# A change to a kernel

A Trainium2 kernel in raw Bass. Each change is traced through the code before it is run; then its result is given, and at the end why.

## The inputs

From the reference program:

~~~python
D_MODEL = 1024
BATCH = 1
SEQ = 128
DEPTH = 1
DEC_BATCH = 1
DEC_SEQ = 512
PAST_LEN = 128
GRID_W = 64
D_SSM = D_MODEL // 2
SSM_CH = 16
N_SSM_GROUPS = D_SSM // SSM_CH
SSM_STATE = 64
D_CONV = D_MODEL // 2
CONV_HEADS = 8
CONV_WIDTH = 3
D_MIX = D_SSM + D_CONV
D_IN = D_SSM + 3 * D_CONV
N_MOD = 6
PEER_HEADS = 8
PEER_NKEYS = 128
PEER_TOPK = 16
PEER_DQ = D_MODEL // 4
N_EXPERTS = PEER_NKEYS ** 2
TOKEN_BLOCK = 128
EPS = 1e-6
kernel_name = "hybrid_s5_shortconv_peer_diffusion_step"
~~~

The reference program's inputs, by name, type and shape:

~~~text
x_prompt: float32 [1, 128, 1024]
x_sample: float32 [1, 512, 1024]
state_ssm_re: float32 [1, 1, 2, 32, 64]
state_ssm_im: float32 [1, 1, 2, 32, 64]
c: float32 [1, 1024]
c_ctx: float32 [1024]
w_mod: float32 [1, 1024, 6144]
b_mod: float32 [1, 6144]
norm1_g: float32 [1, 1024]
norm2_g: float32 [1, 1024]
w_in: float32 [1, 1024, 2048]
lam_re: float32 [1, 2, 32, 64]
lam_im: float32 [1, 2, 32, 64]
log_dt: float32 [1, 2, 32]
b_re: float32 [1, 2, 32, 64, 16]
b_im: float32 [1, 2, 32, 64, 16]
c_re: float32 [1, 2, 32, 16, 64]
c_im: float32 [1, 2, 32, 16, 64]
d_skip: float32 [1, 512]
w_glu: float32 [1, 512, 512]
b_glu: float32 [1, 512]
conv_w: float32 [1, 3, 512]
conv_b: float32 [1, 512]
out_norm_g: float32 [1, 1024]
w_out: float32 [1, 1024, 1024]
w_query: float32 [1, 1024, 2048]
sub_keys: float32 [1, 2, 128, 128]
expert_u: float32 [1, 16384, 1024]
expert_v: float32 [1, 16384, 1024]
final_norm_g: float32 [1024]
~~~

## The kernel

This version passes the check below. Parts that the changes do not touch are left out, as marked.

~~~python
from contextlib import ExitStack
import concourse.bass as bass
from concourse import mybir
F32 = mybir.dt.float32
U32 = mybir.dt.uint32
I32 = mybir.dt.int32
ALU = mybir.AluOpType
ACT = mybir.ActivationFunctionType
AX = mybir.AxisListType
P = 128
D = 1024
KD = D // P
CTX = 128
LAT = 512
T = CTX + LAT
NBLK = T // P
ROW_W = 64
DS = D // 2
DC = D // 2
KS = DS // P
# ... lines 21 to 25 left out
NCC = CTX // Q
NCL = LAT // Q
NCH = NCC + NCL
NQ = 2 * NPAIR
NLAG = 2 * Q - 1
NMOD = 6
NMT = NMOD * KD
MCH = 2
HEADS = 8
TOPK = 16
# ... lines 36 to 41 stand in the diff
PI_IN = 3.1415925
C1 = 6.28125
C2 = 0.0019350051879882812
C3 = TWO_PI - C1 - C2
COL_BMOD = 0
COL_N1 = COL_BMOD + NMT
COL_N2 = COL_N1 + KD
COL_NF = COL_N2 + KD
# ... lines 50 to 54 left out
class Chain:
    def __init__(self, eng, sem, base=0):
        self.eng, self.sem, self.n, self.base = eng, sem, 0, base
    def __call__(self, *instructions, hold=False):
        for ins in instructions:
            self.n += 1
            ins.then_inc(self.sem, 1)
        self.eng.wait_ge(self.sem, self.n + self.base)
        if hold:
            self.eng.nop(nofuse=True)
def build(nc, xT, condT, cols, w_mod, w_u, w_tiles, w_o, ssm, bc, dskip, skT, w_query, table, y_out, st_out, kfull):
    ctx = ExitStack()
    with ctx:
        def sb(name, shape, dt=F32):
            return ctx.enter_context(nc.sbuf_tensor(name, shape, dt))
        def sem(name):
            return ctx.enter_context(nc.semaphore(name))
        bank = [ctx.enter_context(nc.psum_tensor(f"bank{i}", [P, 512], F32)) for i in range(8)]
        hT_r = sb("hT_r", [P, KD * T])
        x_r = sb("x_r", [P, KD * T])
        mix_r = sb("mix_r", [P, KD * T])
        r1 = sb("r1", [P, 17408])
        r2 = sb("r2", [P, 17408])
        hT = hT_r[:, :].rearrange("p (k t) -> p k t", k=KD)
# ... lines 79 to 86 left out
        cc_t = mix_r[:, 0:T]
        pr_t = mix_r[:, T:2 * T]
        cv_t = mix_r[:, 2 * T:3 * T]
        BPT = r1[:, 0:8192].rearrange("p (q r n) -> p q r n", q=NQ, r=2)
        CP = r1[:, 8192:17408].rearrange("p (r q j c) -> p r q j c", r=2, q=NQ, j=Q + 1)
        M = r1[:, 0:4096].rearrange("p (g x) -> p g x", g=NG)
        Hb = r1[:, 4096:4096 + NCH * 2 * NPAIR].rearrange("p (c r q) -> p c r q", c=NCH, r=2)
        wm = r2[:, 0:4096].rearrange("p (a k m) -> p a k m", a=2, k=KD)
        gT = r2[:, 0:KS * T].rearrange("p (k t) -> p k t", k=KS)
# ... lines 96 to 106 left out
        wo = r1[:, 0:8192].rearrange("p (m k c) -> p m k c", m=KD, k=KD)
        rs = r2[:, 15360:15360 + T]
        rs2 = r1[:, 16384:16384 + T]
        sq = [r2[:, 16000:16000 + T], r2[:, 16640:16640 + T]]
        sq2 = [r1[:, 8192:8192 + T], r1[:, 8192 + T:8192 + 2 * T]]
        rows = r1[:, 0:SLOTS * 2 * D].rearrange("p (s x) -> p s x", s=SLOTS)
        wq = r2[:, 0:KD * 2048].rearrange("p (k m) -> p k m", k=KD)
# ... lines 114 to 140 stand in the diff
        cond = sb("cond", [P, KD, 2])
        modT = sb("modT", [P, NMT, 2])
        modrow = sb("modrow", [64, MCH * P])
        gs = sb("gs", [P, KD, 2])
        ssmv = sb("ssmv", [P, 5, NQ])
        sv = sb("sv", [P, 12, NQ])
        kint = sb("kint", [P, NQ], I32)
        AR = sb("AR", [P, 2, NQ])
        AI = sb("AI", [P, 2, NQ])
        fin = sb("fin", [P, 2, NQ])
        scan_a = sb("scan_a", [P, 2, NQ])
        scan_b = sb("scan_b", [P, 2, NQ])
        sk = sb("sk", [P, 2, NKEY])
        eps_c = sb("eps_c", [P, 1])
        frs = sb("frs", [P, P])
        small = sb("small", [P, 4])
        i16 = sb("i16", [P, 2, TOPK], U32)
        pos = sb("pos", [P, TOPK], U32)
        ab = sb("ab", [P, TOPK, 2], U32)
        gidx = sb("gidx", [P, 2, TOPK], U32)
# ... lines 161 to 174 left out
        row_in = [sem(f"row_in{i}") for i in range(SLOTS)]
# ... lines 176 to 196 left out
        xs_ready = sem("xs_ready")
        h_ready = sem("h_ready")
# ... lines 199 to 216 left out
        y_ev = sem("y_ev")
        y_gelu = sem("y_gelu")
        gt_mm = sem("gt_mm")
        gt_ev = sem("gt_ev")
        glu_sig = sem("glu_sig")
        glu_ev = sem("glu_ev")
        mix_ready = sem("mix_ready")
# ... lines 224 to 242 stand in the diff
        x2_ready = sem("x2_ready")
        fsq_ready = sem("fsq_ready")
        fs_mm = sem("fs_mm")
        frt = sem("frt")
        out_ready = sem("out_ready")
        out_dma = sem("out_dma")
        fin_seq = sem("fin_seq")
# ... lines 250 to 253 left out
        assert NM2 % KS == 0 and NM_BODY == 4
        MOD_AT = [None, 0, 2]
        NCONV = 3 * KS
        CP_POOL = 20
        SQ_CONV, SQ_SSM, SQ_2 = KD, KD + KS, KD + 2 * KS
        RT_CONV, RT_SSM, RT_2 = 1, 1 + KS, 2 + KS
        XS_CONV, XS_SSM, XS_2 = KD, KD + KS, KD + KS + 1
# ... lines 261 to 268 stand in the diff
            CW = MCH * P
            sp.dma_start(cond[:, :, :], condT).then_inc(ld_cond, 16)
            sp.dma_start(colv[:, :], cols).then_inc(ld_cond, 16)
            sp.dma_start(ssmv[:, :, :], ssm).then_inc(ld_ssm, 16)
            sp.dma_start(bcs, bc).then_inc(ld_ssm, 16)
            for n in range(2):
                sp.dma_start(wm[:, n, :, :], w_mod_v[:, :, n * CW:(n + 1) * CW]).then_inc(wm_in[n], 16)
            sp.dma_start(hT, xT).then_inc(ld_x, 16)
# ... lines 277 to 306 left out
            for k in range(2, 6):
                sp.dma_start(wq[:, k, :], w_query[:, k, :]).then_inc(ld_wq, 16)
            sp.wait_ge(z_mm, NCONV + KS)
            sp.wait_ge(mix_ready, KS)
            for k in (6, 7):
                sp.dma_start(wq[:, k, :], w_query[:, k, :]).then_inc(ld_wq, 16)
            sp.wait_ge(glu_ev, KS)
            for k in (0, 1):
                sp.dma_start(wq[:, k, :], w_query[:, k, :]).then_inc(ld_wq, 16)
            for b in range(NBLK):
                sp.wait_ge(out_ready, b + 1)
                sp.dma_start(y_out[:, :, b * P:(b + 1) * P], peer.rearrange("p (k t) -> p k t", k=KD)).then_inc(out_dma, 16)
            sp.wait_ge(out_dma, 16 * NBLK)
# ... lines 320 to 322 left out
        def _(pe):
            mm = nc.tensor.matmul
# ... lines 325 to 347 left out
            def add_squares(first, k, count, w, s, b0, b1):
                pe.wait_ge(sq_ready, first + k + 1)
                mm(bank[b0][:, :], w[:, :], s[(first + k) % 2][:, CTX:T], start=(k == 0), stop=(k == count - 1))
                mm(bank[b1][:, 0:CTX], w[:, :], s[(first + k) % 2][:, 0:CTX], start=(k == 0), stop=(k == count - 1)).then_inc(sq_used, 1)
# ... lines 352 to 369 left out
            for s in range(0, Q, 2):
                if s >= 4:
                    pe.wait_ge(u_ev, s - 2)
                for k in range(KD):
                    if s == 0:
                        pe.wait_ge(h_ready, k + 1)
# ... lines 376 to 443 left out
            for g4 in range(NG // 4):
# ... lines 445 to 447 left out
                for j in range(4):
# ... lines 449 to 453 left out
                    for r in range(2):
                        mm(out, HH[rows_a, :, r, 0, pr], CP[rows_a, r, pr, 1:Q + 1, :].rearrange("p j c -> p (j c)"),
                           start=False, stop=False)
                        last = mm(out, Hb[rows_a, :, r, pr], CP[rows_a, r, NPAIR + pr, 0:Q, :].rearrange("p j c -> p (j c)"),
# ... lines 458 to 465 left out
            for n in range(2 * KS):
# ... lines 467 to 470 left out
                for j in range(4):
                    last = nc.tensor.transpose(bank[2 + n % 2][:, j * NCH:(j + 1) * NCH],
                                               Y[:, 4 * th + j, cb_ * P:(cb_ + 1) * P], ident[0:NCH, 0:NCH])
# ... lines 474 to 480 left out
            for m in range(KS):
                add_squares(SQ_SSM, m, KS, ones, sq2, 4, 5)
            def out_part(m, first, ks):
                for k in ks:
                    mm(bank[m % 2][:, :], wo[:, m, k, :], mix[:, k, CTX:T], start=first and k == ks[0], stop=not first and k == ks[-1])
                for k in ks:
                    last = mm(bank[2 + m % 2][:, 0:CTX], wo[:, m, k, :], mix[:, k, 0:CTX],
# ... lines 488 to 496 left out
            for m in range(KD):
                if m >= 2:
                    pe.wait_ge(x1_ready, 2 * (m - 1))
                    out_part(m, True, conv_half)
                out_part(m, False, ssm_half).then_inc(z_mm, 1)
                if m >= 1:
                    add_squares(SQ_2, m - 1, KD, ones, sq2, 4, 5)
            add_squares(SQ_2, KD - 1, KD, ones, sq2, 4, 5)
            def query(t):
# ... lines 506 to 553 stand in the diff
            pe.wait_ge(ld_wq, 16 * KD)
# ... lines 555 to 587 stand in the diff
        def _(act):
            A = nc.scalar.activation
            link = Chain(act, act_seq)
            act.wait_ge(ld_cond, 32)
            A(cond[:, :, :], cond[:, :, :], ACT.Silu).then_inc(silu_done, 1)
            act.wait_ge(ld_ssm, 32)
            A(sv[:, 0, :], ssmv[:, 2, :], ACT.Exp).then_inc(ssm_act, 1)
            act.wait_ge(ssm_dve, 1)
            A(sv[:, 3, :], sv[:, 1, :], ACT.Exp).then_inc(ssm_act, 1)
            act.wait_ge(ssm_dve, 2)
            A(sv[:, 6, :], sv[:, 4, :], ACT.Sin).then_inc(ssm_act, 1)
            A(sv[:, 7, :], sv[:, 5, :], ACT.Sin).then_inc(ssm_act, 1)
# ... lines 600 to 603 left out
            def mod_rows(chunk, a):
                act.wait_ge(mod_mm, chunk + 1)
                row = slice(32 * a, 32 * a + 2)
                A(modrow[row, :], bank[6 + a][row, 0:MCH * P], ACT.Copy).then_inc(mod_row, 1)
            def mod_take(chunk, a):
                act.wait_ge(mod_tr, chunk + 1)
                for m in range(MCH):
                    at = chunk * MCH + m
                    last = A(modT[:, bass.ds(at, 1), :].rearrange("p a c -> p (a c)"), bank[6 + a][:, MCH * P + 2 * m:MCH * P + 2 * m + 2],
                             ACT.Identity, bias=colv[:, bass.ds(at + COL_BMOD, 1)])
# ... lines 614 to 619 left out
            def take_input(g):
                act.wait_ge(bpt_mm, g + 1)
                A(BPT[:, 2 * g:2 * g + 2, :, :].rearrange("p q r n -> p (q r n)"), bank[4 + g % 2][:, :], ACT.Copy).then_inc(bpt_ev, 1)
            def square(src, place, s):
                if place >= 2:
                    act.wait_ge(sq_used, place - 1)
                A(s[place % 2], src, ACT.Square).then_inc(sq_ready, 1)
            def roots(used, o, b0, b1, width, xs):
                act.wait_ge(sq_used, used)
                if xs:
                    act.wait_ge(xs_ready, xs)
                A(o[:, 0:CTX], bank[b1][:, 0:CTX], ACT.Sqrt, scale=1.0 / width, bias=eps_c[:, 0:1]).then_inc(rms_act, 1)
                A(o[:, CTX:T], bank[b0][:, :], ACT.Sqrt, scale=1.0 / width, bias=eps_c[:, 0:1]).then_inc(rms_act, 1)
            def modulate(shift, k, c, lo, hi):
                return A(hT[:, k, lo:hi], hT[:, k, lo:hi], ACT.Identity, scale=gs[:, k, c:c + 1],
                         bias=modT[:, shift * KD + k, c:c + 1])
# ... lines 636 to 644 left out
            for k in range(KD):
                act.wait_ge(xs_ready, k + 1)
                modulate(0, k, 0, 0, CTX)
                modulate(0, k, 1, CTX, T).then_inc(h_ready, 1)
            def take_u(s):
                act.wait_ge(u_mm, s + 1)
                A(uc[:, :, s, :], bank[(s + 2) % 4][0:NCH, :].rearrange("p (g c) -> p g c", g=NG), ACT.Copy).then_inc(u_ev, 1)
# ... lines 652 to 660 left out
            for g4 in range(NG // 4):
                act.wait_ge(ut_mm, g4 + 1)
                A(U[:, 4 * g4:4 * g4 + 4, :].rearrange("p g c -> p (g c)"), bank[2 + g4 % 2][:, 0:4 * NCH], ACT.Copy).then_inc(ut_ev, 1)
# ... lines 664 to 682 left out
            with nc.scalar.Fori(0, KS) as i:
                act.wait_ge(z_mm, i * 3 + 1)
                act.wait_ge(ch_ev, i + 1)
                A(cc_t[:, CTX:T], bank[0][:, :], ACT.Copy)
                A(cc_t[:, 0:CTX], bank[3][:, 0:CTX], ACT.Copy).then_inc(cc_ev, 1)
# ... lines 688 to 694 left out
            A(Hb[:, 0:NCC, :, :], HH[:, NCC - 1::-1, :, 1, :], ACT.Copy).then_inc(hb_ready, 1)
            A(Hb[:, NCC:NCH, :, :], HH[:, NCH - 1:NCC - 1:-1, :, 1, :], ACT.Copy).then_inc(hb_ready, 1)
# ... lines 697 to 700 left out
            for m in range(KS):
                act.wait_ge(y_ev, 2 * m + 2)
                ym = Y[:, :, m * P:(m + 1) * P]
                A(ym, ym, ACT.Gelu_apprx_tanh).then_inc(y_gelu, 1)
            for n in range(2 * KS):
                act.wait_ge(gt_mm, n + 1)
                cb_, th = n // 2, n % 2
                A(gT[:, cb_, :].rearrange("p (c t) -> p t c", t=Q)[:, 4 * th:4 * th + 4, :],
                  bank[2 + n % 2][:, 0:4 * NCH].rearrange("p (t c) -> p t c", t=4), ACT.Copy).then_inc(gt_ev, 1)
            for m in range(KS):
                act.wait_ge(z_mm, NCONV + m + 1)
                A(mix[:, m, CTX:T], bank[m % 2][:, :], ACT.Sigmoid, bias=col(COL_BGLU + m)).then_inc(glu_sig, 1)
                A(mix[:, m, 0:CTX], bank[2 + m % 2][:, 0:CTX], ACT.Sigmoid, bias=col(COL_BGLU + m)).then_inc(glu_sig, 1)
# ... lines 714 to 718 left out
            for k in range(KD):
                act.wait_ge(x1_ready, 2 * k + 2)
                square(xt[:, k, :], SQ_2 + k, sq2)
            roots(SQ_2 + KD, rs2, 4, 5, D, XS_SSM + 1)
            act.wait_ge(mod_ready, 2)
            act.wait_ge(xs_ready, XS_2 + 1)
            for k in range(KD):
# ... lines 726 to 755 stand in the diff
                    act.wait_ge(out_dma, b * 16)
                A(peer[:, 0:512], bank[ACC[b % 2][0]][:, :], ACT.Copy)
                A(peer[:, 512:1024], bank[ACC[b % 2][1]][:, :], ACT.Copy).then_inc(peer_ev, 1)
            def final_square(b):
                act.wait_ge(x2_ready, b + 1)
                A(peer.rearrange("p (k t) -> p k t", k=KD), xt[:, :, b * P:(b + 1) * P], ACT.Square).then_inc(fsq_ready, 1)
# ... lines 762 to 791 stand in the diff
        @block.vector
        def _(dve):
            V = nc.vector
            link = Chain(dve, dve_seq)
            tt, ts, stt = V.tensor_tensor, V.tensor_scalar, V.scalar_tensor_tensor
            dve.wait_ge(ld_ssm, 32)
            dve.wait_ge(ssm_act, 1)
            lre, lim, dt = ssmv[:, 0, :], ssmv[:, 1, :], sv[:, 0, :]
            tt(sv[:, 1, :], lre, dt, ALU.mult).then_inc(ssm_dve, 1)
            link(tt(sv[:, 2, :], lim, dt, ALU.mult))
            link(ts(sv[:, 8, :], sv[:, 2, :], 1.0 / TWO_PI, None, ALU.mult))
            link(V.tensor_copy(kint[:, :], sv[:, 8, :]))
            link(V.tensor_copy(sv[:, 8, :], kint[:, :]))
            link(stt(sv[:, 4, :], sv[:, 8, :], -C1, sv[:, 2, :], ALU.mult, ALU.add))
            link(stt(sv[:, 4, :], sv[:, 8, :], -C2, sv[:, 4, :], ALU.mult, ALU.add))
            link(stt(sv[:, 4, :], sv[:, 8, :], -C3, sv[:, 4, :], ALU.mult, ALU.add))
            link(ts(sv[:, 5, :], sv[:, 4, :], TWO_PI / 4, None, ALU.add))
            link(ts(sv[:, 9, :], sv[:, 5, :], TWO_PI / 2, -TWO_PI, ALU.is_gt, ALU.mult))
            link(tt(sv[:, 5, :], sv[:, 5, :], sv[:, 9, :], ALU.add))
            link(ts(sv[:, 5, :], sv[:, 5, :], PI_IN, -PI_IN, ALU.min, ALU.max))
            ts(sv[:, 4, :], sv[:, 4, :], PI_IN, -PI_IN, ALU.min, ALU.max).then_inc(ssm_dve, 1)
            dve.wait_ge(ssm_act, 4)
            def cmul(o, a, b, t):
                link(tt(o[0], a[0], b[0], ALU.mult), tt(t, a[1], b[1], ALU.mult))
                link(tt(o[0], o[0], t, ALU.subtract))
                link(tt(o[1], a[0], b[1], ALU.mult), tt(t, a[1], b[0], ALU.mult))
                link(tt(o[1], o[1], t, ALU.add))
            link(V.memset(P9[:, 0, 0, :], 1.0), V.memset(P9[:, 0, 1, :], 0.0))
            link(tt(P9[:, 1, 0, :], sv[:, 3, :], sv[:, 7, :], ALU.mult),
                 tt(P9[:, 1, 1, :], sv[:, 3, :], sv[:, 6, :], ALU.mult))
            n = 1
            while n < Q:
                o = [P9[:, n + 1:2 * n + 1, r, :] for r in range(2)]
                x = [P9[:, n:n + 1, r, :].broadcast_to([P, n, NQ]) for r in range(2)]
# ... lines 826 to 828 left out
            link(*[V.tensor_copy(P9r[:, j, :, :], P9[:, Q - j, :, :]) for j in range(Q + 1)])
            link(V.tensor_copy(AR[:, 0, :], P9[:, Q, 0, :]), V.tensor_copy(AR[:, 1, :], P9[:, Q, 0, :]),
                 V.tensor_copy(AI[:, 1, :], P9[:, Q, 1, :]), ts(AI[:, 0, :], P9[:, Q, 1, :], -1.0, None, ALU.mult))
            V.tensor_copy(sv[:, 11, :], sv[:, 3, :]).then_inc(p9_ready, 1)
            link(ts(sv[:, 0, :], P9[:, 1, 0, :], -1.0, None, ALU.add))
            link(tt(sv[:, 1, :], lre, lre, ALU.mult), tt(sv[:, 2, :], lim, lim, ALU.mult))
            link(tt(sv[:, 1, :], sv[:, 1, :], sv[:, 2, :], ALU.add))
            link(V.reciprocal(sv[:, 2, :], sv[:, 1, :]))
            im = P9[:, 1, 1, :]
            link(tt(sv[:, 4, :], sv[:, 0, :], lre, ALU.mult), tt(sv[:, 5, :], im, lim, ALU.mult))
            link(tt(sv[:, 4, :], sv[:, 4, :], sv[:, 5, :], ALU.add))
            link(tt(sv[:, 6, :], im, lre, ALU.mult), tt(sv[:, 7, :], sv[:, 0, :], lim, ALU.mult))
            link(tt(sv[:, 6, :], sv[:, 6, :], sv[:, 7, :], ALU.subtract))
# ... lines 842 to 845 left out
            def chunk_inputs(d):
# ... lines 847 to 852 left out
                V.tensor_copy(sv[:, 9, :], sv[:, 4, :]).then_inc(bp_ready, 1)
            def gains(sc_at, g_at, turn):
                dve.wait_ge(mod_free, turn)
                g = colv[:, g_at:g_at + KD].rearrange("p (k a) -> p k a", a=1).broadcast_to([P, KD, 2])
                stt(gs[:, :, :], modT[:, sc_at * KD:(sc_at + 1) * KD, :], 1.0, g, ALU.add, ALU.mult).then_inc(mod_ready, 1)
# ... lines 858 to 863 left out
            for k in range(KD):
                tt(hT[:, k, :], hT[:, k, :], rs, ALU.mult).then_inc(xs_ready, 1)
# ... lines 866 to 879 left out
            V.tensor_copy(sv[:, 10, :], sv[:, 4, :]).then_inc(cp_ready, 1)
            dve.wait_ge(xs_ready, KD)
            link(V.memset(Bd, 0.0))
            V.tensor_copy(Bd[0:64, :, :, 0:GC], Bb[0:64, :, :, :]).then_inc(bb_ready, 1)
            V.tensor_copy(Bd[64:128, :, :, GC:2 * GC], Bb[64:128, :, :, :]).then_inc(bb_ready, 1)
            dve.wait_ge(ld_dsk, 16)
            dve.wait_ge(ut_mm, NG // 4)
            tt(uc, uc, dsk.rearrange("p (g a c) -> p g a c", g=NG, a=1).broadcast_to([NCH, NG, Q, GC]), ALU.mult).then_inc(ud_ready, 1)
# ... lines 888 to 902 left out
            with nc.vector.Fori(0, KS) as i:
# ... lines 904 to 908 left out
                tt(pr_t[:, 0:CTX], cc_t[:, 0:CTX], bank[4][:, 0:CTX], ALU.mult).then_inc(ch_ev, 1)
                dve.wait_ge(ch_ev, i + 2)
                cl(ts(cv_t, pr_t, w[1], colv[:, bass.ds(i + COL_CB, 1)], ALU.mult, ALU.add))
                for lo, hi, rw in ((0, CTX, CTX), (CTX, T, ROW_W)):
                    pv = pr_t[:, lo:hi].rearrange("p (r w) -> p r w", w=rw)
                    cv = cv_t[:, lo:hi].rearrange("p (r w) -> p r w", w=rw)
                    cl(stt(cv[:, :, 1:rw], pv[:, :, 0:rw - 1], w[0], cv[:, :, 1:rw], ALU.mult, ALU.add))
                    cl(stt(cv[:, :, 0:rw - 1], pv[:, :, 1:rw], w[2], cv[:, :, 0:rw - 1], ALU.mult, ALU.add))
                dve.wait_ge(z_mm, i * 3 + 3)
                out = mix[:, bass.ds(i + KS, 1), :].rearrange("p a t -> p (a t)")
                cl(tt(out[:, CTX:T], cv_t[:, CTX:T], bank[2][:, :], ALU.mult))
                while cl.n < STEP:
                    cl(tt(small[:, 2:3], eps_c[:, :], eps_c[:, :], ALU.mult))
                tt(out[:, 0:CTX], cv_t[:, 0:CTX], bank[5][:, 0:CTX], ALU.mult).then_inc(cb_ev, 1)
                dve.wait_ge(cb_ev, i + 2)
            dve.wait_ge(ud_ready, 1)
            for g4 in range(NG // 4):
                dve.wait_ge(y_mm, g4 + 1)
                for j in range(4):
                    g = 2 * (4 * (g4 // 2) + j) + g4 % 2
                    cj = slice(g * GC, (g + 1) * GC)
                    last = tt(Y[:, :, cj], bank[g4 % 2][0:NCH, j * P:(j + 1) * P].rearrange("p (t c) -> p t c", t=Q),
                              uc[:, g, :, :], ALU.add)
                last.then_inc(y_ev, 1)
                if g4 in NORM_AT:
# ... lines 934 to 937 left out
                    V.tensor_copy(small[:, 2:3], eps_c[:, :]).then_inc(xs_ready, 1)
            dve.wait_ge(gt_ev, 2 * KS)
            for m in range(KS):
                dve.wait_ge(glu_sig, 2 * (m + 1))
                tt(mix[:, m, :], mix[:, m, :], gT[:, m, :], ALU.mult).then_inc(glu_ev, 1)
# ... lines 943 to 946 left out
            V.tensor_copy(small[:, 2:3], eps_c[:, :]).then_inc(xs_ready, 1)
            gains(4, COL_N2, NMT // MCH + 2)
            dve.wait_ge(ld_x2, 16)
            for m in range(KD):
                dve.wait_ge(z_mm, NCONV + KS + m + 1)
                g1 = modT[:, 2 * KD + m, :]
                stt(xt[:, m, CTX:T], bank[m % 2][:, :], g1[:, 1:2], xt[:, m, CTX:T], ALU.mult, ALU.add).then_inc(x1_ready, 1)
                stt(xt[:, m, 0:CTX], bank[2 + m % 2][:, 0:CTX], g1[:, 0:1], xt[:, m, 0:CTX], ALU.mult, ALU.add).then_inc(x1_ready, 1)
            dve.wait_ge(x1_ready, 2 * KD)
            unroot(rs2, RT_2, 0)
            tt(hT[:, :, 0:CTX], xt[:, :, 0:CTX], rs2[:, 0:CTX].rearrange("p (a t) -> p a t", a=1).broadcast_to([P, KD, CTX]),
               ALU.mult).then_inc(xs_ready, 1)
# ... lines 959 to 968 stand in the diff
                cl(*[V.max(m16[:, h, 0:8], sc[:, h, :]) for h in range(2)], hold=True)
                cl(*[V.max_index(i16[:, h, 0:8], m16[:, h, 0:8], sc[:, h, :]) for h in range(2)],
                   *[V.match_replace(sc2[:, h, :], m16[:, h, 0:8], sc[:, h, :], NEG) for h in range(2)], hold=True)
            def next_keys(cl, t):
                cl(*[V.max(m16[:, h, 8:16], sc2[:, h, :]) for h in range(2)], hold=True)
                cl(*[V.max_index(i16[:, h, 8:16], m16[:, h, 8:16], sc2[:, h, :]) for h in range(2)])
            def best_sums(cl, t):
                c2 = cand.rearrange("p (a b) -> p a b", a=TOPK)
                cl(tt(c2, m16[:, 0, :].rearrange("p (a b) -> p a b", b=1).broadcast_to([P, TOPK, TOPK]),
                      m16[:, 1, :].rearrange("p (a b) -> p a b", a=1).broadcast_to([P, TOPK, TOPK]), ALU.add), hold=True)
                cl(V.max(top[:, 0:8], cand), hold=True)
                cl(V.max_index(pos[:, 0:8], top[:, 0:8], cand), V.match_replace(cand2, top[:, 0:8], cand, NEG), hold=True)
            def next_sums(cl, t):
                cl(V.max(top[:, 8:16], cand2), ts(small[:, 0:1], top[:, 0:1], -1.0, None, ALU.mult), hold=True)
                V.max_index(pos[:, 8:16], top[:, 8:16], cand2).then_inc(cand_ready, 1)
                dve.wait_ge(cand_ready, t + 1)
            def match_places(cl, t):
                cl(ts(ab[:, :, 0], pos[:, :], 4, None, ALU.logical_shift_right), ts(ab[:, :, 1], pos[:, :], 15, None, ALU.bitwise_and),
                   ts(i12[:, 0, :], i16[:, 0, :], float(NKEY), None, ALU.mult), V.tensor_copy(i12[:, 1, :], i16[:, 1, :]))
                cl(tt(e4, ab[:, :, :].rearrange("p k (h j) -> p k h j", j=1).broadcast_to([P, TOPK, 2, TOPK]),
# ... lines 989 to 1023 stand in the diff
                xb = xt[:, :, b * P:(b + 1) * P]
                dve.wait_ge(frt, b + 1)
                fl(V.reciprocal(frs[:, :], frs[:, :]))
# ... lines 1027 to 1064 stand in the diff
            for q4 in range(0, CP_POOL, 4):
                q = slice(q4, q4 + 4)
                w = P9 if q4 < NPAIR else P9r
                J = Q + 1
                pw = [w[:, :, r, q].rearrange("p s (q a) -> p q s a", a=1).broadcast_to([P, 4, J, GC]) for r in range(2)]
                cv = [bcs[:, 2 + r, q, :].rearrange("p q (a c) -> p q a c", a=1).broadcast_to([P, 4, J, GC]) for r in range(2)]
                o = [CP[:, r, q, :, :] for r in range(2)]
                T_ = G_.tensor_tensor
# ... lines 1073 to 1075 left out
                link(T_(o[1], o[1], tp, ALU.add))
                link(G_.tensor_scalar(o[1], o[1], -1.0, None, ALU.mult))
            G_.memset(scan_a[:, :, :], 0.0).then_inc(cp_ready, 1)
            pool.wait_ge(s_ev, 16)
            pool.wait_ge(cp_ready, 2)
            link(G_.tensor_copy(fin[:, :, :], HHs[:, NCC, :, :]))
            link(G_.tensor_copy(HHs[:, NCC, :, :], ssmv[:, 3:5, :]), G_.memset(HHs[:, 0, :, :], 0.0))
            def step(cl, prev, cur, hold):
                cl(G_.tensor_tensor(scan_a[:, :, :], prev, AR[:, :, :], ALU.mult),
                   G_.tensor_tensor(scan_b[:, 0, :], prev[:, 1, :], AI[:, 0, :], ALU.mult),
                   G_.tensor_tensor(scan_b[:, 1, :], prev[:, 0, :], AI[:, 1, :], ALU.mult), hold=hold)
                cl(G_.tensor_tensor(scan_a[:, :, :], scan_a[:, :, :], cur, ALU.add), hold=hold)
                cl(G_.tensor_tensor(cur, scan_a[:, :, :], scan_b[:, :, :], ALU.add), hold=hold)
            def at(slot):
                return HHs[:, bass.ds(slot, 1), :, :].rearrange("p a r x -> p (a r) x")
            base, STEP_OPS = link.n, 5
            for first, steps in ((0, NCC - 1), (NCC, NCL - 1)):
                with nc.gpsimd.Fori(0, steps // 3) as i:
                    cl = Chain(pool, pool_seq, i * (3 * STEP_OPS) + base)
                    for j in range(3):
                        step(cl, at(i * 3 + (first + j)), at(i * 3 + (first + j + 1)), True)
                base += steps * STEP_OPS
            link.n = base
# ... lines 1099 to 1105 stand in the diff
                    pool.wait_ge(v_done, G * TOPK + (k + 1))
                    pool.nop(nofuse=True)
                    G_.indirect_dma_start(rows[:, k % SLOTS, :], None, table,
                                          bass.IndirectOffsetOnAxis(gidx[:, e, k:k + 1], 0)).then_inc(row_in[k % SLOTS], 16)
    return nc
def _layout(i):
    import numpy as np
    def colt(v):
        return np.asarray(v).reshape(-1, P).T
    a = {k: np.asarray(v) for k, v in i.items()}
    x = np.concatenate([a["x_prompt"][0], a["x_sample"][0]], axis=0)
    out = {"xT": x.reshape(T, KD, P).transpose(2, 1, 0)}
# ... lines 1118 to 1135 left out
    dt = np.broadcast_to(a["log_dt"][0][:, :, None], (2, NG, NS))
# ... lines 1137 to 1139 left out
    out["dskip"] = np.broadcast_to(a["d_skip"][0][None], (NCH, DS))
# ... lines 1141 to 1144 left out
def kernel(**inputs):
# ... lines 1146 to 1151 left out
    args.append(nc.dram_tensor("y_out", (P, KD, T), F32, kind="ExternalOutput").ap())
# ... lines 1153 to 1160 left out
~~~

## The check

Each version is built for the chip and then run in the instruction-level simulator with its race detector on. The run must end, and the outputs must be finite and agree with the reference within bounds. A version can fail by a data race, a semaphore race, a deadlock, NaN or inf, wrong values, a read of memory that it has not written, or a refusal by the build. The simulator fills memory that was never written with NaN and refuses most reads of bytes that still belong to an earlier tile.

## Change 1, to the kernel above

~~~diff
--- before.py
+++ after.py
@@ -36,6 +36,8 @@
 NKEY = 128
 DQ = 256
 SLOTS = 8
+TG = 32
+NTG = P // TG
 EPS = 1e-6
 NEG = -3.0e38
 TWO_PI = 6.283185307179586
@@ -114,27 +116,25 @@
         peer = r2[:, 16384:17408]
         def mx(a, n):
             return mix_r[:, a:a + n]
-        h2c = [mx(0, 1024), mx(1024, 1024)]
-        q_s = mx(2048, 256)
-        qT = mx(2304, 256).rearrange("p (h t) -> p h t", h=2)
-        sc = mx(2560, 256).rearrange("p (h n) -> p h n", h=2)
-        sc2 = mx(2816, 256).rearrange("p (h n) -> p h n", h=2)
-        cand = mx(3072, 256)
-        cand2 = mx(3328, 256)
-        eq = mx(3584, 512)
-        diag = mx(4096, 512).rearrange("p (a m) -> p a m", a=4)
-        m16 = mx(4608, 32).rearrange("p (h n) -> p h n", h=2)
-        i12 = mx(4640, 32).rearrange("p (h n) -> p h n", h=2)
-        e16 = mx(4672, 16)
-        top = mx(4688, 16)
-        hid = mx(4704, 32).rearrange("p (a n) -> p a n", a=2)
-        gel = mx(4736, 32).rearrange("p (a n) -> p a n", a=2)
-        gate = mx(4768, 32).rearrange("p (a n) -> p a n", a=2)
-        g2b = mx(4800, NBLK * KD).rearrange("p (b k) -> p b k", b=NBLK)
-        idf = mx(4848, TOPK)
+        h2r = [mx(0, 1024), mx(1024, 1024), mx(2048, 1024), r1[:, 16384:17408]]
+        qT = mx(3072, 256).rearrange("p (h t) -> p h t", h=2)
+        sc = mx(3328, 256).rearrange("p (h n) -> p h n", h=2)
+        sc2 = mx(3584, 256).rearrange("p (h n) -> p h n", h=2)
+        cand = mx(3840, 256)
+        cand2 = mx(4096, 256)
+        eq = mx(4352, 512)
+        m16 = mx(4864, 32).rearrange("p (h n) -> p h n", h=2)
+        i12 = mx(4896, 32).rearrange("p (h n) -> p h n", h=2)
+        e16 = mx(4928, 16)
+        top = mx(4944, 16)
+        hid = mx(4960, 32).rearrange("p (a n) -> p a n", a=2)
+        gel = mx(4992, 32).rearrange("p (a n) -> p a n", a=2)
+        gate = mx(5024, 32).rearrange("p (a n) -> p a n", a=2)
+        gi = mx(5056, 32).rearrange("p (a n) -> p a n", a=2)
         ident = sb("ident", [P, P])
         ones = sb("ones", [P, P])
-        zeros = sb("zeros", [P, P])
+        fold = sb("fold", [P, TG])
+        wgt = sb("wgt", [P, 2, NTG, TG])
         headones = sb("headones", [P, P])
         iota = sb("iota", [P, TOPK])
         colv = sb("colv", [P, NCOL])
@@ -224,19 +224,20 @@
         x1_ready = sem("x1_ready")
         q_mm = sem("q_mm")
         q_ev = sem("q_ev")
-        qt_mm = sem("qt_mm")
-        qt_ev = sem("qt_ev")
+        gi_ready = sem("gi_ready")
+        gi_mm = sem("gi_mm")
         sc_mm = sem("sc_mm")
         sc_ev = sem("sc_ev")
         cand_ready = sem("cand_ready")
         exp_done = sem("exp_done")
         topk_done = sem("topk_done")
         topk_seq = sem("topk_seq")
+        act_done = sem("act_done")
         h2c_mm = sem("h2c_mm")
         h2c_ready = sem("h2c_ready")
         dot_done = sem("dot_done")
         gelu_done = sem("gelu_done")
-        diag_ready = sem("diag_ready")
+        wgt_ready = sem("wgt_ready")
         v_done = sem("v_done")
         peer_ev = sem("peer_ev")
         pt_mm = sem("pt_mm")
@@ -261,8 +262,8 @@
         block = ctx.enter_context(nc.Block())
         NORM_AT = [1, 3, 5, 6]
         TOPK_AT = 4
-        EXP_AT = TOPK_AT + 3
         ACC = [(0, 1), (6, 7)]
+        NALL = NBLK * HEADS
         @block.sync
         def _(sp):
             w_mod_v = w_mod.rearrange("(k p) m -> p k m", p=P)
@@ -506,48 +507,54 @@
                 blk, col0 = t // HEADS, (t % HEADS) * DQ
                 if t:
                     pe.wait_ge(sc_ev, t)
-                for k in range(KD):
-                    if t == 0:
-                        pe.wait_ge(h_ready, KD + k + 1)
-                    last = mm(bank[2][:, 0:DQ], hT[:, k, blk * P:(blk + 1) * P], wq[:, k, col0:col0 + DQ],
-                              start=(k == 0), stop=(k == KD - 1))
+                for h in range(2):
+                    for k in range(KD):
+                        if t == 0 and h == 0:
+                            pe.wait_ge(h_ready, KD + k + 1)
+                        last = mm(bank[2][:, h * P:(h + 1) * P], wq[:, k, col0 + h * P:col0 + (h + 1) * P], hT[:, k, blk * P:(blk + 1) * P],
+                                  start=(k == 0), stop=(k == KD - 1))
                 last.then_inc(q_mm, 1)
-            def query_turn(t):
+            def scores(t):
                 pe.wait_ge(q_ev, t + 1)
-                for h in range(2):
-                    last = nc.tensor.transpose(bank[3][:, h * P:(h + 1) * P], q_s[:, h * P:(h + 1) * P], ident[:, :])
-                last.then_inc(qt_mm, 1)
-            def scores(t):
-                pe.wait_ge(qt_ev, t + 1)
                 for h in range(2):
                     last = mm(bank[2][:, DQ + h * P:DQ + (h + 1) * P], qT[:, h, :], sk[:, h, :], start=True, stop=True)
                 last.then_inc(sc_mm, 1)
-            def add_rows(G, k):
-                pe.wait_ge(diag_ready, G * TOPK + k + 1)
+            def spread_experts(t):
+                pe.wait_ge(gi_ready, t + 1)
+                for s in range(4):
+                    for tg in range(NTG):
+                        last = mm(bank[3][TG * s:TG * s + TG, 8 * tg:8 * tg + 8], ident[:, TG * tg:TG * tg + TG], gi[:, :, 4 * s:4 * s + 4],
+                                  start=True, stop=True)
+                last.then_inc(gi_mm, 1)
+            def add_rows(G, g):
+                pe.wait_ge(wgt_ready, 4 * G + g + 1)
                 for h in range(2):
-                    last = mm(bank[ACC[G // HEADS % 2][h]][:, :], diag[:, k % 4, :], rows[:, k % SLOTS, D + h * 512:D + (h + 1) * 512],
-                              start=False, stop=False, skip_group_check=True)
-                last.then_inc(v_done, 1)
+                    for tg in range(NTG):
+                        s = (4 * g + tg) % SLOTS
+                        last = mm(bank[ACC[G // HEADS % 2][h]][TG * tg:TG * tg + TG, :], wgt[:, g % 2, tg, :],
+                                  rows[:, s, D + h * 512:D + (h + 1) * 512],
+                                  start=(G % HEADS == 0 and g == 0), stop=(G % HEADS == HEADS - 1 and g == 3))
+                        if h:
+                            last.then_inc(v_done, 1)
             def turn_hidden(b):
                 if b >= 2:
                     pe.wait_ge(x2_ready, b - 1)
-                for k in range(KD):
-                    last = nc.tensor.transpose(bank[4 + k // 4][:, (k % 4) * P:(k % 4 + 1) * P], hT[:, k, b * P:(b + 1) * P], ident[:, :])
-                last.then_inc(h2c_mm, 1)
-            def clear(b):
-                if b >= 2:
-                    pe.wait_ge(peer_ev, b - 1)
-                for h in range(2):
-                    for j in range(4):
-                        mm(bank[ACC[b % 2][h]][:, j * P:(j + 1) * P], zeros[:, :], zeros[:, :], start=(j == 0), stop=False, skip_group_check=True)
+                for tg in range(NTG):
+                    pe.wait_ge(h2c_ready, NTG * b + tg)
+                    for k in range(KD):
+                        t0 = b * P + tg * TG
+                        four = hT[:, k, t0:t0 + TG].rearrange("p (a t) -> p a t", a=1).broadcast_to([P, 4, TG])
+                        last = mm(bank[4 + k // 4][:, (k % 4) * P:(k % 4 + 1) * P], four, ident[:, :], start=True, stop=True)
+                    last.then_inc(h2c_mm, 1)
             def turn_sums(b):
                 pe.wait_ge(peer_ev, b + 1)
-                pe.wait_ge(h2c_ready, min(b + 2, NBLK))
+                pe.wait_ge(h2c_ready, NTG * min(b + 2, NBLK))
                 for k in range(KD):
                     last = nc.tensor.transpose(bank[4 + k // 4][:, (k % 4) * P:(k % 4 + 1) * P], peer[:, k * P:(k + 1) * P], ident[:, :])
                 last.then_inc(pt_mm, 1)
             def final_squares(b):
                 pe.wait_ge(fsq_ready, b + 1)
+                pe.wait_ge(topk_done, min(b * HEADS + HEADS + 2, NALL))
                 for k in range(KD):
                     last = mm(bank[3][:, DQ:DQ + P], ones[:, :], peer[:, k * P:(k + 1) * P], start=(k == 0), stop=(k == KD - 1))
                 last.then_inc(fs_mm, 1)
@@ -555,33 +562,28 @@
             pe.wait_ge(ld_sk, 16)
             pe.wait_ge(x1_ready, 2 * KD)
             query(0)
-            query_turn(0)
             scores(0)
+            pe.wait_ge(h_ready, 3 * KD)
             turn_hidden(0)
-            clear(0)
-            for G in range(NBLK * HEADS):
+            spread_experts(0)
+            for G in range(NALL):
                 b, head = G // HEADS, G % HEADS
                 t = G + 1
-                ahead = t < NBLK * HEADS
-                for k in range(TOPK):
-                    if k == 0 and ahead:
-                        if t == HEADS:
-                            pe.wait_ge(h_ready, 3 * KD)
-                        query(t)
-                    add_rows(G, k)
-                    if k == 0 and ahead:
-                        query_turn(t)
-                    if k == 1 and ahead:
-                        scores(t)
-                    if head == 0 and b and k == 5:
+                if t < NALL:
+                    query(t)
+                    scores(t)
+                for g in range(4):
+                    if g == 0 and head == 0 and b >= 2:
+                        pe.wait_ge(peer_ev, b - 1)
+                    if g == 3 and head == HEADS - 1 and b < NBLK - 1:
+                        turn_hidden(b + 1)
+                    if g == 3 and t < NALL:
+                        spread_experts(t)
+                    add_rows(G, g)
+                    if head == 0 and b and g == 1:
                         turn_sums(b - 1)
-                    if head == 1 and b and k == 3:
+                    if head == 1 and b and g == 0:
                         final_squares(b - 1)
-                    if head == HEADS - 1 and b < NBLK - 1:
-                        if k == 4:
-                            turn_hidden(b + 1)
-                        if k == 10:
-                            clear(b + 1)
             turn_sums(NBLK - 1)
             final_squares(NBLK - 1)
         @block.scalar
@@ -726,30 +728,24 @@
                 modulate(3, k, 0, 0, CTX).then_inc(h_ready, 1)
             def take_q(t):
                 act.wait_ge(q_mm, t + 1)
-                A(q_s, bank[2][:, 0:DQ], ACT.Copy).then_inc(q_ev, 1)
-            def take_qt(t):
-                act.wait_ge(qt_mm, t + 1)
-                A(qT.rearrange("p h t -> p (h t)"), bank[3][:, 0:DQ], ACT.Copy).then_inc(qt_ev, 1)
+                A(qT.rearrange("p h t -> p (h t)"), bank[2][:, 0:DQ], ACT.Copy).then_inc(q_ev, 1)
             def take_scores(t):
                 act.wait_ge(sc_mm, t + 1)
+                if t:
+                    act.wait_ge(cand_ready, t)
                 A(sc.rearrange("p h t -> p (h t)"), bank[2][:, DQ:2 * DQ], ACT.Copy).then_inc(sc_ev, 1)
             def exps(t):
                 act.wait_ge(cand_ready, t + 1)
                 A(e16, top, ACT.Exp, bias=small[:, 0:1], accum_out=small[:, 1:2]).then_inc(exp_done, 1)
-            def gelu(G, par, k):
-                act.wait_ge(dot_done, G * TOPK + (k + 1))
-                A(gel[:, par, k:k + 1], hid[:, par, k:k + 1], ACT.Gelu_apprx_tanh).then_inc(gelu_done, 1)
-            take_q(0)
-            take_qt(0)
-            take_scores(0)
-            for k in range(KD):
-                act.wait_ge(xs_ready, XS_2 + 1 + k + 1)
-                modulate(3, k, 1, CTX, T).then_inc(h_ready, 1)
-            exps(0)
-            def take_hidden(b):
-                act.wait_ge(h2c_mm, b + 1)
-                A(h2c[b % 2][:, 0:512], bank[4][:, :], ACT.Copy)
-                A(h2c[b % 2][:, 512:1024], bank[5][:, :], ACT.Copy).then_inc(h2c_ready, 1)
+            def gelu(G, par, g):
+                act.wait_ge(dot_done, G * TOPK + 4 * g + 4)
+                A(gel[:, par, 4 * g:4 * g + 4], hid[:, par, 4 * g:4 * g + 4], ACT.Gelu_apprx_tanh).then_inc(gelu_done, 1)
+            def take_hidden(b, tg):
+                act.wait_ge(h2c_mm, NTG * b + tg + 1)
+                if b:
+                    act.wait_ge(dot_done, (b * HEADS - 1) * TOPK + 12 + tg + 1)
+                A(h2r[tg][:, 0:512], bank[4][:, :], ACT.Copy)
+                A(h2r[tg][:, 512:1024], bank[5][:, :], ACT.Copy).then_inc(h2c_ready, 1)
             def take_sums(b):
                 act.wait_ge(v_done, (b + 1) * HEADS * TOPK + SLOTS)
                 if b:
@@ -762,30 +758,37 @@
             def final_root(b):
                 act.wait_ge(fs_mm, b + 1)
                 A(frs[:, :], bank[3][:, DQ:DQ + P], ACT.Sqrt, scale=1.0 / D, bias=eps_c[:, 0:1]).then_inc(frt, 1)
-            take_hidden(0)
-            for G in range(NBLK * HEADS):
+            take_q(0)
+            take_scores(0)
+            for k in range(KD):
+                act.wait_ge(xs_ready, XS_2 + 1 + k + 1)
+                modulate(3, k, 1, CTX, T).then_inc(h_ready, 1)
+            exps(0)
+            for tg in range(NTG):
+                take_hidden(0, tg)
+            for G in range(NALL):
                 b, head = G // HEADS, G % HEADS
                 e, t = G % 2, G + 1
-                for k in range(TOPK):
-                    gelu(G, e, k)
-                    if t < NBLK * HEADS:
-                        if k == 0:
-                            take_q(t)
-                        if k == 1:
-                            take_qt(t)
-                        if k == 2:
-                            take_scores(t)
-                        if k == EXP_AT - 1:
-                            exps(t)
-                    if head == 0 and b and k == 3:
+                more = t < NALL
+                if more:
+                    take_q(t)
+                    take_scores(t)
+                for g in range(4):
+                    if g == 1 and more:
+                        exps(t)
+                    if g == 3 and head == HEADS - 1 and b < NBLK - 1:
+                        for tg in range(NTG - 1):
+                            take_hidden(b + 1, tg)
+                    gelu(G, e, g)
+                    if g == 3 and head == HEADS - 1 and b < NBLK - 1:
+                        take_hidden(b + 1, NTG - 1)
+                    if head == 0 and b and g == 0:
                         take_sums(b - 1)
                     if head == 1 and b:
-                        if k == 0:
+                        if g == 0:
                             final_square(b - 1)
-                        if k == 9:
+                        if g == 2:
                             final_root(b - 1)
-                    if head == HEADS - 1 and b < NBLK - 1 and k == 8:
-                        take_hidden(b + 1)
             take_sums(NBLK - 1)
             final_square(NBLK - 1)
             final_root(NBLK - 1)
@@ -959,10 +962,7 @@
             unroot(rs2, RT_2, 1)
             for k in range(KD):
                 tt(hT[:, k, CTX:T], xt[:, k, CTX:T], rs2[:, CTX:T], ALU.mult).then_inc(xs_ready, 1)
-            for b in range(NBLK):
-                last = V.tensor_copy(g2b[:, b, :], modT[:, 5 * KD:6 * KD, min(b, 1)])
-            link(last)
-            NT = 26
+            NT = 25
             def best_keys(cl, t):
                 dve.wait_ge(sc_ev, t + 1)
                 dve.nop(nofuse=True)
@@ -989,35 +989,46 @@
                       iota[:, :].rearrange("p (k h j) -> p k h j", k=1, h=1).broadcast_to([P, TOPK, 2, TOPK]), ALU.is_equal))
             def experts_and_gates(cl, t, par):
                 cl(tt(e4, e4, i12.rearrange("p (k h) j -> p k h j", k=1).broadcast_to([P, TOPK, 2, TOPK]), ALU.mult))
-                cl(V.tensor_reduce(idf, eq.rearrange("p (k x) -> p k x", k=TOPK), AX.X, ALU.add))
-                cl(V.tensor_copy(gidx[:, par, :], idf))
+                if t:
+                    dve.wait_ge(gi_mm, t)
+                cl(V.tensor_reduce(gi[:, 1, :], eq.rearrange("p (k x) -> p k x", k=TOPK), AX.X, ALU.add))
                 dve.wait_ge(exp_done, t + 1)
                 cl(V.reciprocal(small[:, 3:4], small[:, 1:2]))
-                cl(ts(gate[:, par, :], e16, small[:, 3:4], None, ALU.mult))
-                V.tensor_copy(small[:, 2:3], small[:, 3:4]).then_inc(topk_done, 1)
+                ts(gi[:, 0, :], e16, small[:, 3:4], None, ALU.mult).then_inc(gi_ready, 1)
+            def take_experts(cl, t, par):
+                dve.wait_ge(gi_mm, t + 1)
+                out = bank[3][:, 0:2 * TOPK].rearrange("p (g a k) -> p a k g", g=NTG, a=2)
+                cl(V.tensor_copy(gate[:, par, :].rearrange("p (k g) -> p k g", g=NTG), out[:, 0]))
+                V.tensor_copy(gidx[:, par, :].rearrange("p (k g) -> p k g", g=NTG), out[:, 1]).then_inc(topk_done, 1)
             def topk_stage(cl, t, par, n):
-                if n < 5:
-                    (best_keys, next_keys, best_sums, next_sums, match_places)[n](cl, t)
-                else:
-                    experts_and_gates(cl, t, par)
+                (best_keys, next_keys, best_sums, next_sums, match_places)[n](cl, t)
             e4 = eq.rearrange("p (k h j) -> p k h j", k=TOPK, h=2)
             def dot(G, par, k):
-                s = k % SLOTS
+                s, tg = k % SLOTS, k % NTG
+                if G % HEADS == 0 and k < NTG:
+                    dve.wait_ge(h2c_ready, G // HEADS * NTG + tg + 1)
                 dve.wait_ge(row_in[s], G * 32 + (k // SLOTS + 1) * 16)
-                V.tensor_tensor_reduce(rows[:, s, 0:D], rows[:, s, 0:D], h2c[G // HEADS % 2], 1.0, 0.0, ALU.mult, ALU.add,
+                V.tensor_tensor_reduce(rows[:, s, 0:D], rows[:, s, 0:D], h2r[tg], 1.0, 0.0, ALU.mult, ALU.add,
                                        hid[:, par, k:k + 1]).then_inc(dot_done, 1)
-            def make_diag(G, par, k):
-                dve.wait_ge(gelu_done, G * TOPK + (k + 1))
-                dve.wait_ge(v_done, G * TOPK + (k + SLOTS - 3))
-                ts(diag[:, k % 4, :], ident[:, :], gel[:, par, k:k + 1], gate[:, par, k:k + 1], ALU.mult, ALU.mult).then_inc(diag_ready, 1)
+            def weigh(G, par, g):
+                n = 4 * G + g
+                wl = Chain(dve, act_done, n)
+                dve.wait_ge(gelu_done, n + 1)
+                a = gel[:, par, 4 * g:4 * g + 4]
+                wl(tt(a, a, gate[:, par, 4 * g:4 * g + 4], ALU.mult))
+                if n >= 2:
+                    dve.wait_ge(v_done, 4 * (n - 1) + SLOTS)
+                tt(wgt[:, g % 2, :, :], fold[:, :].rearrange("p (a m) -> p a m", a=1).broadcast_to([P, NTG, TG]),
+                   a.rearrange("p (g m) -> p g m", m=1).broadcast_to([P, NTG, TG]), ALU.mult).then_inc(wgt_ready, 1)
             pk = peer.rearrange("p (k t) -> p k t", k=KD)
             nf = colv[:, COL_NF:COL_NF + KD].rearrange("p (k a) -> p k a", a=1).broadcast_to([P, KD, P])
             def final_add(b):
                 fl = Chain(dve, fin_seq, b * 4)
                 xb = xt[:, :, b * P:(b + 1) * P]
                 dve.wait_ge(pt_mm, b + 1)
+                g2 = modT[:, 5 * KD:6 * KD, min(b, 1):min(b, 1) + 1]
                 fl(*[tt(pk[:, 4 * h:4 * h + 4, :], bank[4 + h][:, :].rearrange("p (k t) -> p k t", k=4),
-                        g2b[:, b, 4 * h:4 * h + 4].rearrange("p (k c) -> p k c", c=1).broadcast_to([P, 4, P]), ALU.mult) for h in range(2)])
+                        g2[:, 4 * h:4 * h + 4, :].broadcast_to([P, 4, P]), ALU.mult) for h in range(2)])
                 tt(xb, xb, pk, ALU.add).then_inc(x2_ready, 1)
             def final_norm(b):
                 fl = Chain(dve, fin_seq, b * 4 + 2)
@@ -1027,38 +1038,45 @@
                 fl(tt(pk, xb, frs[:, :].rearrange("p (a t) -> p a t", a=1).broadcast_to([P, KD, P]), ALU.mult))
                 tt(pk, pk, nf, ALU.mult).then_inc(out_ready, 1)
             cl = Chain(dve, topk_seq)
-            for n in range(6):
+            for n in range(5):
                 topk_stage(cl, 0, 0, n)
+            experts_and_gates(cl, 0, 0)
+            take_experts(cl, 0, 0)
             assert cl.n == NT, cl.n
-            for G in range(NBLK * HEADS):
+            for G in range(NALL):
                 b, head = G // HEADS, G % HEADS
                 e, t = G % 2, G + 1
                 cl = Chain(dve, topk_seq, t * NT)
-                if head == 0:
-                    dve.wait_ge(h2c_ready, b + 1)
-                    dve.nop(nofuse=True)
                 for k in range(TOPK):
-                    if t < NBLK * HEADS and TOPK_AT <= k < TOPK_AT + 6:
-                        topk_stage(cl, t, 1 - e, k - TOPK_AT)
+                    if t < NALL:
+                        if TOPK_AT <= k < TOPK_AT + 5:
+                            topk_stage(cl, t, 1 - e, k - TOPK_AT)
+                        if k == TOPK_AT + 5:
+                            experts_and_gates(cl, t, 1 - e)
+                        if k == TOPK_AT + 8:
+                            take_experts(cl, t, 1 - e)
                     dot(G, e, k)
-                    if k:
-                        make_diag(G, e, k - 1)
+                    if k % 4 == 1 and G * 4 + k // 4:
+                        weigh(*((G, e, k // 4 - 1) if k > 4 else (G - 1, 1 - e, 3)))
                     if head == 0 and b and k == 11:
                         final_add(b - 1)
-                    if head == 1 and b and k == 12:
+                    if head == 1 and b and k == 13:
                         final_norm(b - 1)
-                make_diag(G, e, TOPK - 1)
+            weigh(NALL - 1, 1, 3)
             final_add(NBLK - 1)
             final_norm(NBLK - 1)
         @block.gpsimd
         def _(pool):
             G_ = nc.gpsimd
             link = Chain(pool, pool_seq)
-            link(G_.memset(ident[:, :], 0.0), G_.memset(ones[:, :], 1.0), G_.memset(zeros[:, :], 0.0),
+            link(G_.memset(ident[:, :], 0.0), G_.memset(ones[:, :], 1.0),
                  G_.memset(headones[:, :], 0.0), G_.memset(eps_c[:, :], EPS))
             link(G_.affine_select(out=ident[:, :], in_=ident[:, :], compare_op=ALU.not_equal, fill=1.0, base=0,
                                   pattern=[[-1, P]], channel_multiplier=1))
             link(G_.memset(headones[0:64, 0:64], 1.0), G_.memset(headones[64:128, 64:128], 1.0))
+            link(G_.tensor_tensor(fold[:, :], ident[:, 0:TG], ident[:, TG:2 * TG], ALU.add))
+            for j in range(2, NTG):
+                link(G_.tensor_tensor(fold[:, :], fold[:, :], ident[:, j * TG:(j + 1) * TG], ALU.add))
             G_.iota(iota[:, :], [[1, TOPK]], base=0, channel_multiplier=0, allow_small_or_imprecise_dtypes=True).then_inc(consts, 1)
             pool.wait_ge(p9_ready, 1)
             pool.wait_ge(ld_ssm, 32)
@@ -1099,7 +1117,7 @@
             step(link, HHs[:, NCC - 1, :, :], fin[:, :, :], False)
             G_.memset(scan_a[:, :, :], 0.0).then_inc(scan_seq, 1)
             pool.sem_inc(v_done, SLOTS)
-            for G in range(NBLK * HEADS):
+            for G in range(NALL):
                 e = G % 2
                 pool.wait_ge(topk_done, G + 1)
                 for k in range(TOPK):
~~~

### Trace

1. Hunks in order.
   - Constants: TG=32 and NTG=4 are added.
   - Views of `mix_r` are relaid: `h2r` (4 × 1024, the fourth in `r1[:, 16384:17408]`), `qT`, `sc` and the rest, plus a new `gi`. `q_s`, `diag`, `g2b` and `idf` go. `zeros` goes; `fold` and `wgt` arrive.
   - Semaphores: `qt_mm`, `qt_ev` and `diag_ready` go; `gi_ready`, `gi_mm`, `act_done` and `wgt_ready` arrive.
   - `EXP_AT` goes; `NALL` = 5·8 = 40.
   - PE: `query` writes q transposed into bank 2, `spread_experts` writes bank 3, `add_rows` works by groups of four into 32-partition quadrants, `turn_hidden` goes per tg into banks 4 and 5, and the main loop is reordered.
   - ACT: `take_q` fills `qT`, `gelu` handles four columns, `take_hidden` goes per tg.
   - DVE: NT=25, `experts_and_gates` fills `gi`, and there are new `take_experts` and `weigh`.
   - Pool: `fold` is built.

2. Space and overlap. `gi` ends at 5088, inside the 5120 columns of `mix_r`. `rows` is `r1[:, 0:16384]`, so `h2r[3]` does not meet it. `h2r[3]` does cover `rs2`, `r1[:, 16384:17024]`. Can `rs2` still be read when `take_hidden(0, 3)` writes? ACT first passes `act.wait_ge(xs_ready, XS_2 + 1 + k + 1)` up to k=7, which follows the last DVE multiply by `rs2`. No clash.

3. `fold`: who writes it before `weigh` reads? Pool sums four 32-column pieces of `ident`, so `fold[p, m]` is 1 where p mod 32 = m. Each add is chained by `link`. Pool issues the gathers later, and `dot` waits on `row_in` before any `weigh`. The read is ordered.

4. Index layout. `spread_experts` puts at partition 32s+τ, column 8tg+4a+j, value a for token 32tg+τ and expert 4s+j. `take_experts` reads `"p (g a k) -> p a k g"` and stores at 4j+tg. `dot` uses `h2r[k % NTG]`, so k=4j+tg agrees. In `turn_hidden` the stationary operand repeats 32 tokens four times, so partition 32s+τ of `h2r[tg]` is the same token. `wgt` sums the four s pieces into rows 32tg onward. The arithmetic is consistent. The moving operand `gi[:, :, 4 * s:4 * s + 4]` is [P,2,4] against an output of 8 columns; element counts match, and the Trainium skill does not say whether the builder wants equal ranks.

5. PSUM accumulation. `start=(G % HEADS == 0 and g == 0)` is issued once for each bank and quadrant tg. The skill's PSUM page states that the clear covers one bank over the quadrants written, so the four open quadrant groups of one bank do not clear one another. No later start falls in that quadrant until the next block using the pair. In bank 3 the spread matmuls are each complete alone, and `final_squares` runs its eight matmuls without interruption. Sound.

6. Count for the `topk_seq` chain. `best_keys` 2+4, `next_keys` 2+2, `best_sums` 1+1+2, `next_sums` 2, `match_places` 4+1: 21. `experts_and_gates` adds 3, `take_experts` 1. Total 25, as `NT = 25` and the assert require.

7. Preamble, first trip. PE: `query(0)`, `scores(0)`, wait `h_ready` 3·KD, `turn_hidden(0)`, `spread_experts(0)`. ACT: `take_q(0)`, `take_scores(0)`, eight modulates, `exps(0)`, four `take_hidden`. DVE: stages 0 to 4, `experts_and_gates` (its `exp_done` comes from `exps(0)`, which waits only on `cand_ready` 1), then `take_experts` waiting `gi_mm` 1. PE gets through `turn_hidden(0)` because each `h2c_ready` it needs comes from ACT after `exps(0)`. `gi_ready` is 1, the spread runs, `gi_mm` becomes 1 and `topk_done` becomes 1. The preamble ends.

8. Slot release. `v_done` starts at 8 by `pool.sem_inc(v_done, SLOTS)`, and PE adds one per slot at h=1, in issue order; the TensorE page states that matmuls complete in program order. Pool's row 8 needs `v_done` 9, so it needs one matmul of `add_rows(0, 0)`. For `wgt`, `dve.wait_ge(v_done, 4 * (n - 1) + SLOTS)` means groups up to n−2 are done, which protects the pair of buffers.

9. Main loop G=0, t=1, on DVE. `k % 4 == 1 and G * 4 + k // 4` gives: k=1 skipped (0), k=5 `weigh(0, 0, 0)`, k=9 `weigh(0, 0, 1)`, k=13 `weigh(0, 0, 2)`; `weigh(0, 0, 3)` comes at G=1, k=1. Top-k stages for t=1 run at k=4 to 8, `experts_and_gates` at k=9 and `take_experts` at k=12, since `k == TOPK_AT + 8` with `TOPK_AT = 4`. In the loop body the top-k call stands before `dot` and `weigh`.

10. The same trip on PE. `query(1)` and `scores(1)`; then g=0: `add_rows(0, 0)` waits `wgt_ready` 1; g=1: waits 2; g=2: waits 3, by `pe.wait_ge(wgt_ready, 4 * G + g + 1)`. Only then does g=3 reach `if g == 3 and t < NALL: spread_experts(t)`, which increments `gi_mm` to 2.

11. Question: can DVE at k=12 and PE at g=2 both advance? At k=12 DVE is in `take_experts(cl, 1, 1)` at `dve.wait_ge(gi_mm, t + 1)`, that is `gi_mm` ≥ 2. At that point `gi_mm` is 1 (only `spread_experts(0)`), and `wgt_ready` is 2 (weighs at k=5 and k=9). PE needs `wgt_ready` 3, whose only producer is the `weigh` at k=13, later on the same DVE queue. The spread that would raise `gi_mm` to 2 stands behind that wait on the PE queue. No other line increments either semaphore.

12. Could the queues pass this by reordering? The TensorE page allows only weight loads to move ahead of matmuls, with matmuls in program order; VectorE is strict FIFO; a `wait_ge` blocks its own stream. ACT cannot help: it has run `exps(1)` and then waits for `dot_done` 12, already given by dot 11, after which `gelu(0, 0, 2)` finishes, and `gelu(0, 0, 3)` waits for dots that DVE never issues. The cycle is closed in every schedule.

13. Do earlier waits in this trip clear, so that the stop really is here? `dot` 8 to 11 need rows 8 to 11, released by `add_rows(0, 0)` after `weigh` at k=5. `best_keys` at k=4 needs `sc_ev` 2, given before `gelu(0, 0, 0)`. `exps(1)` needs `cand_ready` 2 from k=7, and DVE's `exp_done` wait is at k=9. All clear.

14. Remaining places. `take_hidden` for b ≥ 1 waits `dot_done` (8b−1)·16+12+tg+1, exactly the last use of `h2r[tg]`. `final_add` reads `modT` directly in place of `g2b`, with matching shapes. `gidx[:, par, :]` is rewritten only after earlier dots saw their rows arrive. None of these is met before the first group.

15. Weighing. The certain fault is the cycle in group G=0: DVE at k=12 waits for `gi_mm` 2, and PE before its g=2 rows waits for `wgt_ready` 3. It does not depend on timing. The residual doubt is a build refusal over the three-dimensional matmul operands, which no printed line supports. No data race was found ahead of the stop. The forecast is that the run hangs.

Verdict before the run: it deadlocks (chance of passing: 3 in 100).

### Result

The version was refused by the build.

~~~text
AssertionError: matmul: the stationary operand (lhsT) lowers to [[5120, 128], [0, 4], [1, 32]], which must be a [K, M] pattern with exactly one free dimension (got 3 dims including the partition dim); slice or rearrange lhsT so its free dims merge (the compiler back end: "RHS AP can only have one free dimension")
  line 1173, in kernel: build(nc, *args)
  line 323, in build: @block.tensor
  line 567, in _: turn_hidden(0)
  line 547, in turn_hidden: last = mm(bank[4 + k // 4][:, (k % 4) * P:(k % 4 + 1) * P], four, ident[:, :], start=True, stop=True)
~~~

## Trying a fix

The message refuses the stationary operand of `turn_hidden(0)`: `[5120, 128], [0, 4], [1, 32]` is the partition dimension plus two free ones, and lhsT may have one. The change's `four` repeats TG=32 tokens by a zero step, which no rearrange merges. A repair must still fill all four quadrants: four matmuls with 32 plain columns each, as `spread_experts` already writes quadrants. `add_rows` has plain operands too.

Behind it stands the cycle of steps 9 to 11: `take_experts` at k=12 precedes the third `weigh`, while the spread follows `add_rows(G, 2)`. Spreading at g=2 needs only `gi_ready` from k=9. Bank 3 has another gap: nothing orders `final_root`'s read before the next spread's write. PE therefore waits for `frt` there, which ACT raises after dot 11.

~~~diff
--- before.py
+++ after.py
@@ -544,6 +544,7 @@
                     for k in range(KD):
                         t0 = b * P + tg * TG
-                        four = hT[:, k, t0:t0 + TG].rearrange("p (a t) -> p a t", a=1).broadcast_to([P, 4, TG])
-                        last = mm(bank[4 + k // 4][:, (k % 4) * P:(k % 4 + 1) * P], four, ident[:, :], start=True, stop=True)
+                        for s in range(4):
+                            last = mm(bank[4 + k // 4][TG * s:TG * s + TG, (k % 4) * P:(k % 4 + 1) * P],
+                                      hT[:, k, t0:t0 + TG], ident[:, :], start=True, stop=True)
                     last.then_inc(h2c_mm, 1)
             def turn_sums(b):
@@ -578,5 +579,7 @@
                     if g == 3 and head == HEADS - 1 and b < NBLK - 1:
                         turn_hidden(b + 1)
-                    if g == 3 and t < NALL:
+                    if g == 2 and t < NALL:
+                        if head == 1 and b:
+                            pe.wait_ge(frt, b)
                         spread_experts(t)
                     add_rows(G, g)
~~~

Each stationary slice now has one free dimension, and partition 32s+τ still receives the same token; one `h2c_mm` increment per tg stays on the last matmul. The spread precedes both the third weight group and `turn_hidden(b + 1)`, so `take_experts` can finish at k=12. The `frt` wait needs only dots up to k=11. The main risk is a further build refusal, for instance over `gi[:, :, 4 * s:4 * s + 4]` as moving operand, or a race in the new ordering. A pass is somewhat likelier than not. Chance of passing: 60 in 100.

The patched version passed the check.

The run confirms both repairs together: the build accepts the 32-column slices and the loop ends within bounds; it was not run on a chip. The patch cures the refusal and the cycle, keeping the change's design. The forecast's "needs only dots up to k=11" names only the dots: `final_root` also waits for `fs_mm`. PE raises that in `final_squares`, earlier on its queue than the `frt` wait, so the wait closes no new cycle. No run tested the added `frt` wait alone.

## Why change 1 failed

The rule that decides the case comes from the message: lhsT must be a [K, M] pattern with exactly one free dimension, and a total of 128 columns does not replace it. Before the change `turn_hidden` transposed the plain slice `hT[:, k, b * P:(b + 1) * P]`, which has one.

The second fault's rule is that each queue runs its waits in order: a wait must not stand ahead, on its queue, of the increment that its own producer needs first. Before the change DVE formed the gates and indices from its own results and ACT's exponentials, with no wait for PE at that point.

On a chip. The build refuses this version, so no program exists and nothing reaches a chip.

The trace in hindsight. Step 4 missed the fault. It described the stationary operand that "repeats 32 tokens four times", checked only which token lands on which partition, and never wrote out the pattern. It questioned the rank of the moving operand `gi[:, :, 4 * s:4 * s + 4]` instead, which the patched version keeps. Step 7 then let PE run through `turn_hidden(0)`, and step 15 said that no printed line supports a refusal, though `broadcast_to([P, 4, TG])` is such a line.

The cycle of steps 10 to 12 does follow from the code, but the refusal came first, so no run showed it. The error was in ranking it first.

Step 5 called bank 3 sound after looking only at the accumulation. ACT's read in `final_root` and PE's next spread use different columns of that bank with no order between them. The Trainium skill's PSUM page states that two engines that access one bank and quadrant at the same time collide even at disjoint columns.

To carry over. When a change feeds a broadcast or rearranged view to a matmul as its stationary operand, write out its [step, count] pairs and see whether the free dimensions merge into one, before tracing any semaphore.
